# A change to a kernel

A Trainium2 kernel in raw Bass. Each change is traced through the code before it is run; then its result is given, and at the end why.

## The inputs

From the reference program:

~~~python
D_MODEL = 1024
BATCH = 1
SEQ = 256
DEPTH = 2
HEAD_DIM = 128
QBLOCK = 128
A_HEADS = 4
A_KV_RANK = 256
IDX_HEADS = 4
IDX_DIM = 64
DSA_TOPK = 256
B_HEADS = 4
CMP_LEN = 32
CMP_STRIDE = 16
SEL_BLOCK = 64
N_SEL = 8
WINDOW = 512
C_HEADS = 8
NUM_BUCKETS = 32
MAX_DISTANCE = 128
D_FF = 2816
N_EXPERTS = 8
TOP_K = 2
EXPERT_FF = 3584
RMS_EPS = 1e-6
NEG_BIG = -1e30
N_EVEN = (DEPTH + 1) // 2
N_ODD = DEPTH // 2
EVEN_SPLITS = (A_HEADS * HEAD_DIM, A_KV_RANK, IDX_HEADS * IDX_DIM, IDX_DIM, IDX_HEADS,
               B_HEADS * HEAD_DIM, 6 * HEAD_DIM, 3 * B_HEADS)
EVEN_IN = sum(EVEN_SPLITS)
MIX_EVEN = (A_HEADS + B_HEADS) * HEAD_DIM
MIX_ODD = C_HEADS * HEAD_DIM
kernel_name = 'hybrid_dsa_nsa_stickbreak_moe'
_drawn_inputs = setup_inputs
def setup_inputs(seed: int = 0) -> dict:
    key = jax.random.key(seed)
    ks = jax.random.split(key, 32)
    f32 = jnp.float32
    def nrm(k, shape, scale):
        return jax.random.normal(k, shape, f32) * scale
    def gain(k, shape):
        return 1.0 + 0.02 * jax.random.normal(k, shape, f32)
    hd = HEAD_DIM
    return {
        'x': nrm(ks[0], (BATCH, SEQ, D_MODEL), 1.0),
        'rel_bias': nrm(ks[1], (NUM_BUCKETS, A_HEADS + B_HEADS), 0.2),
        'ev_norm_mix': gain(ks[2], (N_EVEN, D_MODEL)),
        'ev_w_in': nrm(ks[3], (N_EVEN, D_MODEL, EVEN_IN), D_MODEL ** -0.5),
        'ev_kv_norm': gain(ks[4], (N_EVEN, A_KV_RANK)),
        'ev_w_uk': nrm(ks[5], (N_EVEN, A_KV_RANK, hd), A_KV_RANK ** -0.5),
        'ev_w_uv': nrm(ks[6], (N_EVEN, A_KV_RANK, hd), A_KV_RANK ** -0.5),
        'ev_cmp_pos': nrm(ks[7], (N_EVEN, 2, CMP_LEN, hd), 0.02),
        'ev_cmp_w1': nrm(ks[8], (N_EVEN, 2, CMP_LEN * hd, hd), (CMP_LEN * hd) ** -0.5),
        'ev_cmp_w2': nrm(ks[9], (N_EVEN, 2, hd, hd), hd ** -0.5),
        'ev_w_out': nrm(ks[10], (N_EVEN, MIX_EVEN, D_MODEL), MIX_EVEN ** -0.5),
        'ev_norm_ffn': gain(ks[11], (N_EVEN, D_MODEL)),
        'ev_w_gate': nrm(ks[12], (N_EVEN, D_MODEL, D_FF), D_MODEL ** -0.5),
        'ev_w_up': nrm(ks[13], (N_EVEN, D_MODEL, D_FF), D_MODEL ** -0.5),
        'ev_w_down': nrm(ks[14], (N_EVEN, D_FF, D_MODEL), D_FF ** -0.5),
        'od_norm_mix': gain(ks[15], (N_ODD, D_MODEL)),
        'od_w_qkv': nrm(ks[16], (N_ODD, D_MODEL, 3 * MIX_ODD), D_MODEL ** -0.5),
        'od_w_out': nrm(ks[17], (N_ODD, MIX_ODD, D_MODEL), MIX_ODD ** -0.5),
        'od_norm_ffn': gain(ks[18], (N_ODD, D_MODEL)),
        'od_w_router': nrm(ks[19], (N_ODD, D_MODEL, N_EXPERTS), D_MODEL ** -0.5),
        'od_w_gate': nrm(ks[20], (N_ODD, N_EXPERTS, D_MODEL, EXPERT_FF), D_MODEL ** -0.5),
        'od_w_up': nrm(ks[21], (N_ODD, N_EXPERTS, D_MODEL, EXPERT_FF), D_MODEL ** -0.5),
        'od_w_down': nrm(ks[22], (N_ODD, N_EXPERTS, EXPERT_FF, D_MODEL), EXPERT_FF ** -0.5),
        'final_norm': gain(ks[23], (D_MODEL,)),
    }
def setup_inputs(seed=0):
    import zlib
    import numpy as np
    out = dict(_drawn_inputs(seed))
    spreads = {}
    factors = {'ev_kv_norm': 8.0,
     'ev_cmp_pos': 4.459,
     'od_norm_ffn': 2.718,
     'final_norm': 8.401,
     'od_norm_mix': 3.641}
    for name, (base, spread) in spreads.items():
        noise = np.random.default_rng([zlib.crc32(name.encode()), seed]).standard_normal(out[name].shape)
        drawn = base * np.exp(spread * noise) if base else spread * noise
        out[name] = __import__('jax').numpy.asarray(drawn.astype(out[name].dtype))
    for name, factor in factors.items():
        out[name] = (out[name] * factor).astype(out[name].dtype)
    return out
~~~

## The kernel

This version passes the check below. Parts that the changes do not touch are left out, as marked.

~~~python
from contextlib import ExitStack
import numpy as np
import concourse.bass as bass
from concourse import mybir
F32 = mybir.dt.float32
F32R = mybir.dt.float32r
ALU = mybir.AluOpType
ACT = mybir.ActivationFunctionType
AX = mybir.AxisListType
P = 128
SEQ = 256
D = 1024
KD = D // P
T = SEQ // P
# ... lines 15 to 27 left out
NE = 8
EPS = 1e-6
NEG = -1e30
UNSEEN = -1e38
TAKEN = -3e38
# ... lines 33 to 91 left out
def build(nc, x_d, rel_bias, ev_norm_mix, ev_w_in, ev_kv_norm, ev_w_uk, ev_w_uv, ev_cmp_pos, ev_cmp_w1,
# ... lines 93 to 130 left out
    U_MOE = len(units)
# ... lines 132 to 134 left out
    U_END = U_MOE + NE * PER
# ... lines 136 to 143 left out
    def landed(n):
        if n < U_MOE:
            return landed_at[n]
        return slot_total[n % R] + 16 * len([m for m in range(U_MOE, n + 1) if m % R == n % R])
    def shape_of(n):
        if n < U_MOE:
            return units[n][1:]
        kind, c, _ = moe_order[(n - U_MOE) % PER]
        w = D if kind == "down" else MOE_CHUNKS[c][1]
        return UNIT // w, w
    def slot_of(n):
        return n % H if n < U_MOE else (n - U_MOE) % HM
    def frees_slot(n):
        if n < U_MOE:
            return n - H + 1
        if n >= U_MOE + HM:
# ... lines 160 to 162 left out
        return max(m for m in range(U_MOE) if slot_of(m) == slot_of(n)) + 1
    buckets_d = nc.inline_tensor(bucket_rows(), "bucket_rows").ap()
    diag_d = nc.dram_tensor("bias_by_distance", [CH, SEQ + P], F32).ap()
    with ExitStack() as ctx:
        def sb(name, shape, dt=F32):
            return ctx.enter_context(nc.sbuf_tensor(name, shape, dt))
# ... lines 169 to 174 left out
        work = sb("work", [P, 4, D])
# ... lines 176 to 186 left out
        xs_hi = nc.alloc_sbuf_tensor_at("xs_hi", [P, T, D], F32R, offset=arena_at)
        xs_lo = nc.alloc_sbuf_tensor_at("xs_lo", [P, T, D], F32R, offset=arena_at + 4 * KD * SEQ)
# ... lines 189 to 205 left out
        w2 = sb("w2", [P, 2, HD])
        pos_sb = sb("pos_sb", [CMP_LEN, 2, HD])
        posT = sb("posT", [P, 2, CMP_LEN])
        kv_gain = sb("kv_gain", [P, RANK])
        wr = sb("wr", [P, KD, NE])
        wr_hi = sb("wr_hi", [P, KD * NE + P], F32R)
        wr_lo = sb("wr_lo", [P, KD * NE + P], F32R)
        small = sb("small", [P, T, 16])
        gates = sb("gates", [P, T, 12])
        stat = sb("stat", [P, 8])
        hid = sb("hid", [NCP, 2 * HD])
        hidT = sb("hidT", [P, 2, NCP])
        ckT = sb("ckT", [P, NCP])
        cv = sb("cv", [NCP, HD])
        negmax = sb("negmax", [P, 2, 4])
        expsum = sb("expsum", [P, 2, 4])
        inv = sb("inv", [P, 2, 4])
        top8 = sb("top8", [P, 8])
        rlog = sb("rlog", [P, T, 16])
# ... lines 225 to 230 stand in the diff
        rpick = sb("rpick", [P, T, 16])
        rplace = sb("rplace", [P, T, 16])
        rcount = sb("rcount", [P, NE])
        most = sb("most", [1, 1])
        most_i = sb("most_i", [1, 1], mybir.dt.int32)
        iota = sb("iota", [P, P])
        before = sb("before", [P, P])
        place = sb("place", [P, T, P], F32R)
        placeT = sb("placeT", [P, SEQ], F32R)
        ones = sb("ones", [P, SEQ])
        root = sb("root", [P, 1])
        idle_sb = sb("idle_sb", [P, W], F32R)
        ps = ctx.enter_context(nc.psum_tensor("ps", [P, 8, W], F32))
        iqT = kv[:, 0:2 * SEQ].rearrange("p (b s) -> p b s", b=2)
        ikT = kv[:, 2 * SEQ:3 * SEQ]
        akT = kv[:, 3 * SEQ:4 * SEQ]
        skT = kv[:, 4 * SEQ:5 * SEQ]
        wkT = kv[:, 5 * SEQ:6 * SEQ]
        av = kv[:, 6 * SEQ:7 * SEQ].rearrange("p (t d) -> p t d", t=T)
# ... lines 250 to 253 left out
        def blk_part(part, j):
            first = (2 * part + j) * CMP_LEN * NCP
            return blk[:, first:first + CMP_LEN * NCP]
        def blk_window(part, j, place):
            first = ((2 * part + j) * CMP_LEN + place) * NCP
# ... lines 259 to 263 left out
        hankel = work[:, 2:4, :].rearrange("p a (b s) -> p (a b) s", s=SEQ)
# ... lines 265 to 276 left out
        xs_ready = sem("xs_ready")
# ... lines 278 to 339 left out
        router_max = sem("router_max")
        router_exp = sem("router_exp")
# ... lines 342 to 344 left out
        xs_hi_ready = sem("xs_hi_ready")
        xs_lo_ready = sem("xs_lo_ready")
        picks_ready = sem("picks_ready")
        places_done = sem("places_done")
        count_ready = sem("count_ready")
# ... lines 350 to 365 left out
        dve_chain = sem("dve_chain")
# ... lines 367 to 386 left out
        def logit_tile(b, n):
            return work[:, b % 2, :].rearrange("p (h s) -> p h s", h=4)[:, :, 0:n]
        def prob_tile(b, n):
            return work[:, 2 + b % 2, :].rearrange("p (h s) -> p h s", h=4)[:, :, 0:n]
# ... lines 391 to 412 left out
        def first_of(e):
            return U_MOE + e * PER
# ... lines 415 to 418 left out
        def dense_h(c):
            return hd if c % 2 else work[:, 2:4, :]
        def few(eng):
            eng.wait_ge(count_ready, 1)
            return eng.value_load(most_i[0:1, 0:1], min_val=0, max_val=SEQ) <= P
        @block.sync
        def _(sp):
# ... lines 426 to 442 left out
            for t in range(T):
                sp.wait_ge(out_ready, t + 1)
                sp.dma_start(out_d[0, P * t:P * t + P, :], work[:, t, :]).then_inc(out_stored, 16)
# ... lines 446 to 450 left out
        def _(pool):
# ... lines 452 to 454 left out
            pool.affine_select(out=ident[:], in_=ident[:], compare_op=ALU.not_equal, fill=1.0, base=0,
                               pattern=[[-1, P]], channel_multiplier=1).then_inc(ident_ready, 1)
            pool.wait_ge(flip_ready, 1)
            pool.affine_select(out=flip[:], in_=flip[:], compare_op=ALU.not_equal, fill=1.0, base=-(P - 1),
# ... lines 459 to 461 left out
            pool.memset(before[:], 1.0).then_inc(iota_ready, 1)
            pool.wait_ge(iota_ready, 2)
            pool.affine_select(out=before[:], in_=before[:], compare_op=ALU.is_gt, fill=0.0, base=0,
# ... lines 465 to 471 left out
            pool.affine_select(out=bias_kT[:], in_=bias_kT[:], compare_op=ALU.is_ge, fill=NEG, base=P,
                               pattern=[[0, 8], [-1, SEQ]], channel_multiplier=1).then_inc(bias_masked, 1)
            pool.wait_ge(gates_ready, 1)
            pool.affine_select(out=gates[:, 0, 0:BH], in_=gates[:, 0, 0:BH], compare_op=ALU.is_ge, fill=0.0,
                               base=-(CMP_LEN - 1), pattern=[[0, BH]], channel_multiplier=1)\
                .then_inc(gates_masked, 1)
            for i, t in enumerate((1, 0)):
                pool.wait_ge(idx_summed, i + 1)
                n = P * (t + 1)
                pool.affine_select(out=iscore[:, t, 0:n], in_=iscore[:, t, 0:n], compare_op=ALU.is_ge, fill=UNSEEN,
                                   base=P * t, pattern=[[-1, n]], channel_multiplier=1).then_inc(idx_masked, 1)
            pool.wait_ge(xs_ready, 2)
            pool.dma_start(gain[:, 0, :], row_to_all(gains[2])).then_inc(gain_loaded[2], 16)
            pool.wait_ge(xs_ready, 4)
            pool.dma_start(gain[:, 1, :], row_to_all(gains[3])).then_inc(gain_loaded[3], 16)
            pool.wait_ge(xs_ready, 6)
            pool.dma_start(gain[:, 0, :], row_to_all(gains[4])).then_inc(gain_loaded[4], 16)
            for b in range(NSTICK + 1):
                if b < NSTICK:
# ... lines 491 to 493 left out
                    pool.affine_select(out=lt, in_=lt, compare_op=ALU.is_gt, fill=1.0, base=0,
                                       pattern=[[0, 4], [-1, P]], channel_multiplier=1).then_inc(rest_masked, 1)
                if b:
# ... lines 497 to 499 left out
                    pool.affine_select(out=pt, in_=pt, compare_op=ALU.is_gt, fill=0.0, base=0,
                                       pattern=[[0, 4], [-1, P]], channel_multiplier=1).then_inc(stick_masked, 1)
        @block.scalar
        def _(act):
# ... lines 504 to 507 left out
            def split(n, e=None):
# ... lines 509 to 511 left out
                act.activation(unit(hi, n), unit(raw, n), ACT.Copy).then_inc(hi_ready, 1)
            def splits_to(n):
                while done[0] < n:
                    split(done[0])
                    done[0] += 1
            def norm_std(count, col=0, tile1=None):
                act.activation(root[:], root[:], ACT.Sqrt)
                if tile1 is not None:
                    for signal, value in tile1:
                        act.wait_ge(signal, value)
                    act.activation(work[:, 1, :], x[:, 1, :], ACT.Square, accum_out=stat[:, 1:2])\
# ... lines 523 to 525 left out
            def xT_high(i):
                for b in range(4):
                    act.wait_ge(xT_done, 4 * i + b + 1)
                    act.activation(xT_hi[:, 2 * b:2 * b + 2, :],
                                   ps[:, b, :].rearrange("p (k s) -> p k s", k=2), ACT.Copy)\
# ... lines 531 to 533 left out
            splits_to(1)
# ... lines 535 to 542 left out
            splits_to(2)
            act.wait_ge(diag_done, 1)
            act.activation(diag_sb[:], ps[0:CH, 7, 0:SEQ + P], ACT.Copy).then_inc(diag_copied, 1)
            splits_to(H)
            def projected(n, ahead=2):
                splits_to(n + ahead)
                act.wait_ge(units_used, n)
            projected(2)
            act.activation(iqT, score_psum(0, SEQ)[:, 0:2, :], ACT.Copy).then_inc(proj_copied, 1)
            act.activation(ikT, ps[:, 1, 0:SEQ], ACT.Copy).then_inc(proj_copied, 1)
            projected(4)
            act.activation(qT[:, 0:4, :], score_psum(2, SEQ), ACT.Copy).then_inc(proj_copied, 1)
            for a in range(4):
                act.wait_ge(bias_flipped, a + 1)
                act.activation(bias_kT[:, 2 * a:2 * a + 2, :], ps[:, 4 + a, :].rearrange("p (h s) -> p h s", h=2),
                               ACT.Copy).then_inc(bias_copied, 1)
            projected(6)
            act.activation(tok[:], ps[:, 4:6, :], ACT.Copy).then_inc(proj_copied, 1)
# ... lines 561 to 571 left out
            act.activation(qT[:, 4:8, :], score_psum(2, SEQ), ACT.Copy).then_inc(proj_copied, 1)
            act.wait_ge(latT_done, 1)
            act.activation(latT[:], ps[:, 4, :].rearrange("p (k s) -> p k s", k=2), ACT.Copy)\
                .then_inc(latT_copied, 1)
            projected(10, 1)
            act.activation(rawT, score_psum(0, SEQ)[:, 0:2, :], ACT.Copy).then_inc(proj_copied, 1)
            act.activation(kv[:, 4 * SEQ:6 * SEQ].rearrange("p (b s) -> p b s", b=2),
                           score_psum(0, SEQ)[:, 2:4, :], ACT.Copy).then_inc(proj_copied, 1)
            act.wait_ge(akv_done, 1)
            act.activation(akT, ps[:, 5, 0:SEQ], ACT.Copy).then_inc(akv_copied, 1)
            act.activation(av, ps[:, 5, SEQ:W].rearrange("p (t d) -> p t d", t=T), ACT.Copy).then_inc(akv_copied, 1)
            for j in range(2):
                act.wait_ge(blk_made, j + 1)
                act.activation(blk_part(0, j), work[:, 1, W * j:W * j + W], ACT.Copy).then_inc(blk_hi_ready, 1)
            splits_to(U_CMP + 3)
# ... lines 587 to 593 left out
            def copy_probT(b, n, bank):
                act.wait_ge(probT_done, b + 1)
                if n < P:
                    act.activation(probT[0:n, 0], ps[0:n, bank, :].rearrange("p (h q) -> p h q", h=4),
                                   ACT.Copy).then_inc(probT_copied, 1)
                else:
                    act.activation(probT[:, 0:n // P], ps[:, bank:bank + n // P, :].rearrange("p t (h q) -> p t h q", h=4),
                                   ACT.Copy).then_inc(probT_copied, 1)
            def heads_hi(g, heads, t, bank):
                act.activation(xT_hi[:, heads, P * t:P * t + P], ps[:, bank, :].rearrange("p (h q) -> p h q", h=4),
                               ACT.Copy).then_inc(oT_hi_ready, 1)
            exps(0)
            exps(1)
            splits_to(U_CMP + 4)
            for b in range(NBATCH):
                copy_probT(b, keys(b), 4)
                if b == 3:
                    act.wait_ge(ckv_done, 1)
                    act.activation(ckT[:, 0:NCMP], ps[:, 7, 0:NCMP], ACT.Copy).then_inc(ckv_copied, 1)
                    act.activation(cv[0:NCMP, :], ps[0:NCMP, 7, HD:2 * HD], ACT.Copy).then_inc(ckv_copied, 1)
# ... lines 614 to 622 left out
                if b < 3:
                    splits_to(U_CMP + 5 + b)
                if b == 2:
                    act.wait_ge(hidT_done, 1)
                    act.activation(hidT[:], ps[:, 7, 2 * HD:2 * HD + 2 * NCP].rearrange("p (j n) -> p j n", j=2),
                                   ACT.Copy).then_inc(hidT_copied, 1)
            splits_to(U_FFN + H - 1)
            def ffn(chunks, first):
                ends = bounds(chunks)
                total = len(ffn_order(chunks))
                def to(n):
                    splits_to(first + min(n, total))
                def hT_high(c, t):
                    w = chunks[c][1]
                    act.wait_ge(hT_done, T * c + t + 1)
                    act.activation(hT_hi[:, 0:w // P, P * t:P * t + P],
                                   ps[:, 7, 0:w].rearrange("p (j q) -> p j q", q=P), ACT.Copy)\
                        .then_inc(hT_hi_ready, 1)
                for c, (g_end, u_end, d_end) in enumerate(ends):
# ... lines 642 to 644 left out
                    for t in range(T):
# ... lines 646 to 648 left out
                        act.activation(work[:, 0, W * t:W * t + w], ps[:, 4 + (4 * c + t) % 3, 0:w], ACT.Silu)\
# ... lines 650 to 659 left out
            splits_to(U_QKV + H)
# ... lines 661 to 671 left out
            for g in range(6):
                if g >= 4:
                    sigmoids(g - 4)
                splits_to(U_QKV + 2 * g + 4)
                act.wait_ge(units_used, U_QKV + 2 * g + 2)
                if g < 2:
                    act.activation(qT[:, 4 * g:4 * g + 4, :], score_psum(2 * g, SEQ), ACT.Copy, scale=SCALE)\
                        .then_inc(proj_copied, 1)
                elif g < 4:
                    act.activation(bias_kT[:, 4 * g - 8:4 * g - 4, :], score_psum(2 * g, SEQ), ACT.Copy)\
                        .then_inc(proj_copied, 1)
                else:
                    act.activation(v1[:, :, W * (g - 4):W * (g - 4) + W], ps[:, 2 * g - 8:2 * g - 6, :], ACT.Copy)\
                        .then_inc(proj_copied, 1)
            splits_to(U_WO[1] + H)
            for b in range(NSTICK):
                t, g = STICK[b]
                copy_probT(NBATCH + b, P * (t + 1), 0)
                if b + 2 < NSTICK:
                    sigmoids(b + 2)
                act.wait_ge(pv_done, NBATCH + b + 1)
                heads_hi(4 + b, slice(4 * g, 4 * g + 4), t, 2 + b % 2)
# ... lines 694 to 708 stand in the diff
                    act.wait_ge(gathered, 2 * e + b + 1)
                    act.activation(xg_hi[:, 4 * b:4 * b + 4, :], ps[:, 4 + b, :].rearrange("p (k s) -> p k s", k=4),
                                   ACT.Copy).then_inc(xg_hi_ready, 1)
            def y_high(e):
                act.wait_ge(units_used, first_of(e + 1))
                act.activation(y_hi, ps[:, 0:2, :].rearrange("p a n -> p (a n)"), ACT.Copy).then_inc(y_hi_ready, 1)
            def silu(e, c):
                w = MOE_CHUNKS[c][1]
                act.wait_ge(units_used, first_of(e) + UP_AT[c])
                if e or c:
                    act.wait_ge(g_h_done, NCH * e + c)
                act.activation(work[:, 0, 0:w], ps[:, 4:4 + w // W, :].rearrange("p a n -> p (a n)"), ACT.Silu)\
                    .then_inc(g_silu_done, 1)
            def g_hT_high(e, s):
                act.wait_ge(g_hT_done, NSUB * e + s + 1)
                act.activation(hT_hi[:, :, hT_slot(NSUB * e + s)], ps[:, 7, :].rearrange("p (j q) -> p j q", q=P),
                               ACT.Copy).then_inc(g_hT_hi_ready, 1)
            fits = few(act)
            with act.If(fits):
                done[0] = U_MOE + HM
                gathered_high(0)
                for e in range(NE):
                    def used(k):
                        splits_to(min(first_of(e) + k + 3, U_END))
# ... lines 733 to 743 left out
                    act.activation(placeT[:], ps[:, 6, 0:SEQ], ACT.Copy).then_inc(placeT_ready, 1)
# ... lines 745 to 760 left out
                splits_to(U_END)
                y_high(NE - 1)
                act.wait_ge(scatter_added, 4 * NE - 2)
            with act.Else():
                def dense_pair(i, stop):
                    done = [HM]
                    def used(k):
                        while done[0] < min(k + 3, stop):
                            split(U_MOE + done[0], i)
                            done[0] += 1
                    for ep in range(2):
                        for c, (_, w) in enumerate(MOE_CHUNKS):
# ... lines 773 to 775 left out
                            for t in range(T):
                                act.activation(work[:, t, 0:w], ps[:, 4 + 2 * t:4 + 2 * t + w // W, :].rearrange(
                                    "p a n -> p (a n)"), ACT.Silu).then_inc(silu_done, 1)
                            for cd in ([c - 1] if c else []) + ([c] if c == NCH - 1 else []):
                                for b, s in enumerate(SUBS[cd]):
                                    used(PER * ep + DOWN_AT[cd] + 2 * b)
                                    act.wait_ge(hT_done, at(F_T + NSUB * ep + s + 1, i, 2 * NSUB))
                                    for t in range(T):
                                        ins = act.activation(hT_hi[:, :, P * t:P * t + P],
                                                             ps[:, 4 + t, :].rearrange("p (j q) -> p j q", q=P),
                                                             ACT.Copy)
# ... lines 787 to 794 left out
        def _(dve):
            chain = [0]
            def link(ins):
                chain[0] += 1
                ins.then_inc(dve_chain, 1)
                dve.wait_ge(dve_chain, chain[0])
            done = [0]
            def split(n, e=None):
                dve.wait_ge(hi_ready, at(n + 1, e, PAIR))
                dve.tensor_tensor(unit(lo, n), unit(raw, n), unit(hi, n).bitcast(F32), ALU.subtract)\
                    .then_inc(lo_ready, 1)
            def splits_to(n):
                while done[0] < n:
                    split(done[0])
                    done[0] += 1
            def rms(i, src, width, col, vcount):
                link(dve.tensor_tensor_reduce(work[:, 0, 0:width], src, src, 1.0, 0.0, ALU.mult, ALU.add,
                                              stat[:, col:col + 1]))
                dve.wait_ge(squares_done, i + 1)
                dve.tensor_scalar(stat[:, col:col + 2], stat[:, col:col + 2], 1.0 / width, EPS, ALU.mult, ALU.add)\
                    .then_inc(var_ready, 1)
                dve.wait_ge(std_ready, vcount)
                link(dve.reciprocal(stat[:, col + 2:col + 4], stat[:, col + 2:col + 4]))
            def norm(i, vcount):
                rms(i, x[:, 0, :], D, 0, vcount)
                dve.wait_ge(gain_loaded[i], 16)
                for t in range(T):
                    dve.scalar_tensor_tensor(out=work[:, t, :], in0=x[:, t, :], scalar=stat[:, 2 + t:3 + t],
                                             in1=gain[:, i % 2, :], op0=ALU.mult, op1=ALU.mult)\
                        .then_inc(xs_ready if i < 4 else out_ready, 1)
            def xT_low(i):
                for b in range(4):
                    dve.wait_ge(xT_hi_ready, 4 * i + b + 1)
                    dst = xT_lo[:, 2 * b:2 * b + 2, :]
                    dve.tensor_tensor(dst, ps[:, b, :].rearrange("p (k s) -> p k s", k=2),
# ... lines 830 to 835 stand in the diff
            dve.memset(ones[:], 1.0).then_inc(ones_ready, 1)
            dve.wait_ge(x_loaded, 16)
            norm(0, 1)
            splits_to(1)
            xT_low(0)
            splits_to(4)
            dve.wait_ge(proj_copied, 2)
            link(dve.tensor_copy(small[:], ps[:, 1, SEQ:SEQ + 32].rearrange("p (t n) -> p t n", t=T)))
            dve.tensor_scalar(small[:, :, 0:4], small[:, :, 0:4], 0.5, None, ALU.mult).then_inc(small_copied, 1)
            dve.wait_ge(pos_done, 1)
            dve.tensor_copy(posT[:], ps[:, 6, 0:2 * CMP_LEN].rearrange("p (j l) -> p j l", j=2)).then_inc(pos_copied, 1)
            splits_to(8)
            dve.wait_ge(proj_copied, 4)
            dve.wait_ge(xT_done, 4)
            for t in range(T):
                link(dve.tensor_tensor_reduce(work[:, 1, RANK * t:RANK * t + RANK], tok[:, t, 0:RANK],
                                              tok[:, t, 0:RANK], 1.0, 0.0, ALU.mult, ALU.add, stat[:, 4 + t:5 + t]))
            dve.tensor_scalar(stat[:, 4:6], stat[:, 4:6], 1.0 / RANK, EPS, ALU.mult, ALU.add).then_inc(var_ready, 1)
            def index_sum(i, t):
# ... lines 855 to 858 left out
                link(dve.tensor_scalar(dst, sc[:, 0, :], small[:, t, 0:1], None, ALU.mult))
                for h in range(1, 4):
                    ins = dve.scalar_tensor_tensor(out=dst, in0=sc[:, 2 * (h % 2) + h // 2, :],
                                                   scalar=small[:, t, h:h + 1], in1=dst, op0=ALU.mult, op1=ALU.add)
                    if h < 3:
                        link(ins)
                ins.then_inc(idx_summed, 1)
            def top_keys(i, t):
# ... lines 867 to 869 left out
                for r in range(TOPK // 8):
                    link(dve.max(top8[:], src))
                    link(dve.match_replace(topw[:, 0:n], top8[:], src, TAKEN))
                    src = topw[:, 0:n]
                link(dve.tensor_tensor(iscore[:, t, 0:n], topw[:, 0:n], iscore[:, t, 0:n], ALU.is_equal))
# ... lines 875 to 877 left out
            link(dve.reciprocal(stat[:, 6:8], stat[:, 6:8]))
            dve.wait_ge(small_loaded, 16 * 6)
            for t in range(T):
                dve.scalar_tensor_tensor(out=tok[:, t, 0:RANK], in0=tok[:, t, 0:RANK], scalar=stat[:, 6 + t:7 + t],
                                         in1=kv_gain[:], op0=ALU.mult, op1=ALU.mult).then_inc(lat_ready, 1)
            splits_to(10)
# ... lines 884 to 889 left out
            for j in range(2):
                both = work[:, 1, W * j:W * j + W].rearrange("p (l n) -> p l n", n=NCP)
                src = rawT[:, j, :].rearrange("p (n l) -> p l n", l=half)
                dve.memset(both[:, :, NCMP:NCP], 0.0)
                for a in range(2):
                    ins = dve.tensor_tensor(both[:, half * a:half * a + half, 0:NCMP], src[:, :, a:a + NCMP],
                                            posT[:, j, half * a:half * a + half].unsqueeze(2)
                                            .broadcast_to([P, half, NCMP]), ALU.add)
                ins.then_inc(blk_made, 1)
            for j in range(2):
                dve.wait_ge(blk_hi_ready, j + 1)
                dve.tensor_tensor(blk_part(1, j), work[:, 1, W * j:W * j + W], blk_part(0, j).bitcast(F32),
                                  ALU.subtract).then_inc(blk_ready, 1)
            splits_to(U_CMP + 3)
            def gelu():
                dve.wait_ge(units_used, U_CMP + 4)
                link(dve.tensor_copy(hid[:], ps[0:NCP, 7, 0:2 * HD]))
                link(dve.tensor_tensor(hid2, hid[:], hid[:], ALU.mult))
                link(dve.tensor_scalar(hid2, hid2, 0.044715, 1.0, ALU.mult, ALU.add))
                dve.tensor_tensor(hid2, hid2, hid[:], ALU.mult).then_inc(gelu_arg, 1)
                dve.wait_ge(gelu_exp, 1)
                link(dve.tensor_scalar(hid3, hid3, 1.0, None, ALU.add))
                link(dve.reciprocal(hid3, hid3))
                dve.tensor_tensor(hid[:], hid[:], hid3, ALU.mult).then_inc(hid_ready, 1)
            def logits(b):
# ... lines 915 to 918 left out
                link(dve.scalar_tensor_tensor(out=lt, in0=score_psum(2 * (b % 2), n), scalar=SCALE, in1=key_bias(b),
                                              op0=ALU.mult, op1=ALU.add))
                if kind == "dsa":
                    out_of = iscore[:, t, 0:n].unsqueeze(1).broadcast_to([P, 4, n])
                    link(dve.scalar_tensor_tensor(out=lt, in0=out_of, scalar=NEG, in1=lt, op0=ALU.mult, op1=ALU.add))
                dve.tensor_reduce(negmax[:, b % 2, :], lt, AX.X, ALU.max, negate=True).then_inc(logits_ready, 1)
            def normalise(b):
# ... lines 926 to 929 left out
                link(dve.reciprocal(iv, expsum[:, b % 2, :]))
                if kind != "dsa":
                    br = ("cmp", "sel", "win").index(kind)
                    link(dve.tensor_tensor(iv, iv, gates[:, t, 4 * br:4 * br + 4], ALU.mult))
                pt = prob_tile(b, n)
                dve.tensor_tensor(pt, pt, iv.unsqueeze(2).broadcast_to([P, 4, n]), ALU.mult)\
                    .then_inc(probs_ready, 1)
            def heads_lo(i, heads, t, bank):
                dve.wait_ge(oT_hi_ready, i + 1)
                dve.tensor_tensor(xT_lo[:, heads, P * t:P * t + P], ps[:, bank, :].rearrange("p (h q) -> p h q", h=4),
                                  xT_hi[:, heads, P * t:P * t + P].bitcast(F32), ALU.subtract).then_inc(oT_ready, 1)
# ... lines 941 to 945 left out
            splits_to(U_CMP + 4)
            for b in range(NBATCH):
# ... lines 948 to 956 left out
                if b < 3:
                    splits_to(U_CMP + 5 + b)
            def add_out(layer):
                for n in range(2):
                    splits_to(min(U_WO[layer] + 2 * n + 4, U_MOE))
                    dve.wait_ge(units_used, U_WO[layer] + 2 * n + 2)
                    for t in (1, 0):
                        xs = x[:, t, W * n:W * n + W]
                        ins = dve.tensor_tensor(xs, xs, ps[:, out_bank(layer, t, n), :], ALU.add)
                        if (t, n) == (1, 1):
                            ins.then_inc(x_added, 1)
                        else:
                            link(ins)
            add_out(0)
            splits_to(U_FFN + H - 1)
            norm(1, 3)
            xT_low(1)
            def ffn(chunks, first):
                ends = bounds(chunks)
                total = len(ffn_order(chunks))
                def to(n):
                    splits_to(first + min(n, total))
                def hT_low(c, t):
                    w = chunks[c][1]
                    dve.wait_ge(hT_hi_ready, T * c + t + 1)
                    dve.tensor_tensor(hT_lo[:, 0:w // P, P * t:P * t + P],
                                      ps[:, 7, 0:w].rearrange("p (j q) -> p j q", q=P),
                                      hT_hi[:, 0:w // P, P * t:P * t + P].bitcast(F32), ALU.subtract)\
                        .then_inc(hT_ready, 1)
                for c, (g_end, u_end, d_end) in enumerate(ends):
# ... lines 987 to 992 left out
                    for t in range(T):
# ... lines 994 to 997 left out
                        dve.tensor_tensor(work[:, 1, W * t:W * t + w], work[:, 0, W * t:W * t + w],
                                          ps[:, 4 + (4 * c + 2 + t) % 3, 0:w], ALU.mult).then_inc(h_done, 1)
# ... lines 1000 to 1004 left out
                for t in (1, 0):
                    for n in range(2):
                        xs = x[:, t, W * n:W * n + W]
                        ins = dve.tensor_tensor(xs, xs, ps[:, 2 * t + n, :], ALU.add)
# ... lines 1009 to 1013 left out
            splits_to(U_QKV + H - 1)
            norm(2, 4)
            xT_low(2)
            def sticks(b):
# ... lines 1018 to 1024 left out
                for h in range(4):
                    ins = dve.tensor_tensor_scan(pt[:, h, 0:n - 1][:, ::-1], lt[:, h, 1:n][:, ::-1],
                                                 ones[:, 0:n - 1], 1.0, ALU.mult, ALU.mult)
                link(ins)
                dve.wait_ge(beta_ready, b + 1)
                dve.tensor_tensor(pt, beta, pt, ALU.mult).then_inc(sticks_done, 1)
            splits_to(U_QKV + 10)
            sticks(0)
            splits_to(U_QKV + 12)
            sticks(1)
            splits_to(U_WO[1] + H)
            for b in range(NSTICK):
                if b and b + 1 < NSTICK:
                    sticks(b + 1)
                t, g = STICK[b]
                heads_lo(4 + b, slice(4 * g, 4 * g + 4), t, 2 + b % 2)
            add_out(1)
            norm(3, 5)
            dve.wait_ge(wr_hi_ready, 1)
# ... lines 1044 to 1077 stand in the diff
                                            ALU.is_equal, ALU.mult)
                ins.then_inc(place_ready, 1)
            def gathered_low(e):
                for b in range(2):
                    dve.wait_ge(xg_hi_ready, 2 * e + b + 1)
                    dst = slice(4 * b, 4 * b + 4)
                    dve.tensor_tensor(xg_lo[:, dst, :], ps[:, 4 + b, :].rearrange("p (k s) -> p k s", k=4),
                                      xg_hi[:, dst, :].bitcast(F32), ALU.subtract).then_inc(xg_ready, 1)
            def y_low(e):
                dve.wait_ge(y_hi_ready, e + 1)
                dve.tensor_tensor(y_lo, ps[:, 0:2, :].rearrange("p a n -> p (a n)"), y_hi.bitcast(F32), ALU.subtract)\
                    .then_inc(y_ready, 1)
            def add_scattered(i, e):
                dve.wait_ge(scattered, 4 * e + i + 1)
                t = scatter_tile(i, e)
                xs = x[:, t, W * (i % 2):W * (i % 2) + W]
                dve.scalar_tensor_tensor(out=xs, in0=ps[:, scatter_bank(i, e), :], scalar=rgate[:, t, e:e + 1],
                                         in1=xs, op0=ALU.mult, op1=ALU.add).then_inc(scatter_added, 1)
            def multiply(e, c):
                w = MOE_CHUNKS[c][1]
                dve.wait_ge(units_used, first_of(e) + UP_AT[c] + KD * w // UNIT)
                dve.wait_ge(g_silu_done, NCH * e + c + 1)
                if e or c:
                    dve.wait_ge(g_hT_done, NSUB * e + SUBS[c][0])
                dve.tensor_tensor(work[:, 1, 0:w], work[:, 0, 0:w],
                                  ps[:, 2:2 + w // W, :].rearrange("p a n -> p (a n)"), ALU.mult).then_inc(g_h_done, 1)
            def g_hT_low(e, s):
                dve.wait_ge(g_hT_hi_ready, NSUB * e + s + 1)
                dst = hT_slot(NSUB * e + s)
                dve.tensor_tensor(hT_lo[:, :, dst], ps[:, 7, :].rearrange("p (j q) -> p j q", q=P),
# ... lines 1108 to 1113 stand in the diff
                done[0] = U_MOE + HM
                gathered_low(0)
                for e in range(NE):
                    def used(k):
                        splits_to(min(first_of(e) + k + 2, U_END))
                    if e:
                        used(0)
                        y_low(e - 1)
                    used(GATE_AT[1])
                    multiply(e, 0)
                    if e:
                        add_scattered(0, e - 1)
                    used(GATE_AT[1] + 2)
                    g_hT_low(e, 0)
                    if e:
                        add_scattered(1, e - 1)
                    used(UP_AT[1])
                    if e:
                        add_scattered(2, e - 1)
# ... lines 1133 to 1159 left out
                splits_to(U_END)
# ... lines 1161 to 1164 left out
            with dve.Else():
                def dense_pair(i, stop):
                    done = [HM]
                    def used(k):
                        while done[0] < min(k + 2, stop):
                            split(U_MOE + done[0], i)
                            done[0] += 1
                    for ep in range(2):
                        for c, (_, w) in enumerate(MOE_CHUNKS):
# ... lines 1174 to 1177 left out
                            for t in range(T):
                                dve.tensor_tensor(dense_h(c)[:, t, 0:w], work[:, t, 0:w],
                                                  ps[:, 4 + 2 * t:4 + 2 * t + w // W, :].rearrange("p a n -> p (a n)"),
                                                  ALU.mult).then_inc(h_done, 1)
                            for cd in ([c - 1] if c else []) + ([c] if c == NCH - 1 else []):
                                for b, s in enumerate(SUBS[cd]):
                                    used(PER * ep + DOWN_AT[cd] + 2 * b)
                                    dve.wait_ge(hT_hi_ready, at(F_T + NSUB * ep + s + 1, i, 2 * NSUB))
                                    for t in range(T):
                                        ins = dve.tensor_tensor(hT_lo[:, :, P * t:P * t + P],
                                                                ps[:, 4 + t, :].rearrange("p (j q) -> p j q", q=P),
                                                                hT_hi[:, :, P * t:P * t + P].bitcast(F32),
                                                                ALU.subtract)
# ... lines 1191 to 1193 left out
                        for t in range(T):
                            gate = rgate[:, t, 2 * i + ep:2 * i + ep + 1] if isinstance(i, int) \
                                else rgate[:, t, bass.ds(i * 2 + ep, 1)]
                            for m in range(2):
                                xs = x[:, t, W * m:W * m + W]
                                ins = dve.scalar_tensor_tensor(out=xs, in0=ps[:, 2 * t + m, :], scalar=gate, in1=xs,
                                                               op0=ALU.mult, op1=ALU.add)
# ... lines 1201 to 1208 left out
        def _(pe):
# ... lines 1210 to 1248 left out
            def transpose_x(i):
                for t in range(T):
                    pe.wait_ge(xs_ready, 2 * i + t + 1)
                    for b in range(4):
                        for k in range(2):
                            o = k * SEQ + t * P
                            ins = pe.transpose(ps[:, b, o:o + P], work[:, t, P * (2 * b + k):P * (2 * b + k) + P], ident[:])
# ... lines 1256 to 1259 left out
            def keep_busy(count, bank):
                for _ in range(count):
                    pe.matmul(ps[:, bank, :], idle_sb[:, 0:P], idle_sb[:], start=True, stop=True)
            pe.wait_ge(idle_ready, 1)
            keep_busy(24, 6)
# ... lines 1265 to 1317 left out
            def compress(i):
                if i == 0:
                    keep_busy(12, 6)
# ... lines 1321 to 1377 left out
            for b in range(NBATCH):
                kind, t = BATCH[b]
                n, g = keys(b), GROUP[b]
                if b == 2:
                    keep_busy(8, 5)
# ... lines 1383 to 1393 left out
                if b in (1, 4):
                    keep_busy(7, 6 + g % 2)
# ... lines 1396 to 1413 left out
            keep_busy(15, 5)
            transpose_x(1)
            def ffn(chunks, first):
# ... lines 1417 to 1443 left out
                def transpose_h(c, t):
# ... lines 1445 to 1450 left out
                    for j in range(nj):
                        ins = pe.transpose(ps[:, 7, P * j:P * j + P], work[:, 1, W * t + j:W * t + w:nj], ident[:])
# ... lines 1453 to 1481 left out
            keep_busy(38, 5)
# ... lines 1483 to 1525 left out
                                        skip_group_check=True)
                ins.then_inc(pv_done, 1)
            project_out(1, 2, 1)
            for u in range(3):
                project_out(1, u, 0)
            for t in (1, 0):
                project_out(1, 3, t)
            keep_busy(15, 3)
            transpose_x(3)
            pe.wait_ge(wr_ready, 1)
            for k in range(KD):
                if k % 4 == 0:
                    features(3, k // 4)
                window = slice(NE * k, NE * k + P)
                ins = three(ps[:, 4, 0:SEQ], wr_hi[:, window], wr_lo[:, window], xT_hi[:, k, :], xT_lo[:, k, :],
                            k == 0, k == KD - 1)
            ins.then_inc(logitT_done, 1)
            pe.wait_ge(logitT_copied, 1)
            for t in range(T):
# ... lines 1545 to 1563 stand in the diff
                    out = ps[:, 4 + k // 4, P * (k % 4):P * (k % 4) + P]
                    for t in range(T):
                        for part in (xs_hi, xs_lo):
                            ins = pe.matmul(out, part[:, t, P * k:P * k + P], place[:, t, :], start=(t == 0 and part is xs_hi),
                                            stop=(t == T - 1 and part is xs_lo))
                    if k % 4 == 3:
                        ins.then_inc(gathered, 1)
            def scatter(i, e):
                if i == 0:
                    pe.wait_ge(y_ready, e + 1)
                    pe.wait_ge(placeT_ready, e + 1)
                elif e < NE - 1:
                    pe.wait_ge(scatter_added, 4 * e + i)
                cols = slice(W * (i % 2), W * (i % 2) + W)
                t = scatter_tile(i, e)
                to_tok = placeT[:, P * t:P * t + P]
                out = ps[:, scatter_bank(i, e), :]
                pe.matmul(out, to_tok, y_hi[:, cols], start=True, stop=False)
                pe.matmul(out, to_tok, y_lo[:, cols], start=False, stop=True).then_inc(scattered, 1)
# ... lines 1583 to 1614 left out
                    for jj in range(2):
                        j = 2 * (q % 2) + jj
                        for m in range(2):
                            cols = slice(W * m, W * m + W)
                            ins = three(ps[:, m, :], hT_hi[:, j, rows], hT_lo[:, j, rows], wh[:, jj, cols],
                                        wl[:, jj, cols], s == 0 and j == 0, s == NSUB - 1 and j == 3)
                    ins.then_inc(units_used, 1)
            def g_transpose_h(e, s, c):
                pe.wait_ge(g_h_done, NCH * e + c + 1)
                if NSUB * e + s:
                    pe.wait_ge(g_hT_ready, NSUB * e + s)
                f = W * (s - SUBS[c][0])
                for j in range(4):
                    ins = pe.transpose(ps[:, 7, P * j:P * j + P], work[:, 1, f + j:f + W:4], ident[:])
                ins.then_inc(g_hT_done, 1)
            def transpose_place(e):
                if e:
                    pe.wait_ge(scatter_added, 4 * e)
                for t in range(T):
# ... lines 1634 to 1640 stand in the diff
                    pe.wait_ge(xg_ready, 2 * e + 2)
                    gate(e, 0, 0, 1)
                    up(e, 0, 0, 1)
                    if e:
                        scatter(0, e - 1)
                    gate(e, 1, 0, 1)
                    g_transpose_h(e, 0, 0)
                    if e:
                        scatter(1, e - 1)
                    gate(e, 1, 2, 3)
                    if e:
                        scatter(2, e - 1)
                    up(e, 1, 0, 1)
                    if e:
                        scatter(3, e - 1)
                    up(e, 1, 2, 3)
                    down(e, 0, 0, 1)
                    transpose_place(e)
                    gate(e, 2, 0, 1)
# ... lines 1660 to 1676 left out
                keep_busy(9, 6)
# ... lines 1678 to 1750 left out
~~~

## The check

Each version is built for the chip and then run in the instruction-level simulator with its race detector on. The run must end, and the outputs must be finite and agree with the reference within bounds. A version can fail by a data race, a semaphore race, a deadlock, NaN or inf, wrong values, a read of memory that it has not written, or a refusal by the build. The simulator fills memory that was never written with NaN and refuses most reads of bytes that still belong to an earlier tile.

## Change 1, to the kernel above

~~~diff
--- before.py
+++ after.py
@@ -225,6 +225,7 @@
         rsel = sb("rsel", [P, T, 16])
         rexp = sb("rexp", [P, T, NE])
         rtop = sb("rtop", [P, T, 8])
+        rtop8 = sb("rtop8", [P, T, 8])
         rneg = sb("rneg", [P, T])
         rsum = sb("rsum", [P, T])
         rgate = sb("rgate", [P, T, 16])
@@ -694,15 +695,17 @@
             splits_to(U_MOE)
             norm_std(5, tile1=[(x_added, 3)])
             act.activation(wr_hi[:, 0:KD * NE], wr[:].rearrange("p k e -> p (k e)"), ACT.Copy).then_inc(wr_hi_ready, 1)
+            for t in range(T):
+                act.wait_ge(xs_ready, 6 + t + 1)
+                act.activation(xs_hi[:, t], work[:, t, :], ACT.Copy).then_inc(xs_hi_ready, 1)
             xT_high(3)
             act.activation(root[:], root[:], ACT.Exp)
-            splits_to(U_MOE + 1)
             act.wait_ge(logitT_done, 1)
             act.activation(rlogT, ps[0:NE, 4, 0:SEQ], ACT.Copy).then_inc(logitT_copied, 1)
+            splits_to(U_MOE + 1)
+            act.wait_ge(router_max, 1)
             for t in range(T):
-                act.wait_ge(router_max, t + 1)
                 act.activation(rexp[:, t], rlog[:, t, 0:NE], ACT.Exp, bias=rneg[:, t:t + 1]).then_inc(router_exp, 1)
-                act.activation(xs_hi[:, t], work[:, t, :], ACT.Copy).then_inc(xs_hi_ready, 1)
             splits_to(U_MOE + HM)
             def gathered_high(e):
                 for b in range(2):
@@ -830,6 +833,8 @@
                                       xT_hi[:, 2 * b:2 * b + 2, :].bitcast(F32), ALU.subtract).then_inc(xT_ready, 1)
             dve.memset(idle_sb[:].bitcast(F32), 0.0).then_inc(idle_ready, 1)
             dve.memset(root[:], 1.0)
+            for part, fill in ((rlog, TAKEN), (rtop, TAKEN), (rgate, 0.0), (rpick, 0.0), (rplace, 0.0)):
+                dve.memset(part[:], fill)
             for part in (wr_hi, wr_lo):
                 dve.memset(part[:, KD * NE:].bitcast(F32), 0.0)
             dve.memset(blk[:, 4 * CMP_LEN * NCP:].bitcast(F32), 0.0)
@@ -1044,34 +1049,26 @@
             dve.tensor_tensor(wr_lo[:, 0:KD * NE], wr[:].rearrange("p k e -> p (k e)"),
                               wr_hi[:, 0:KD * NE].bitcast(F32), ALU.subtract).then_inc(wr_ready, 1)
             xT_low(3)
-            link(dve.memset(rlog[:], TAKEN))
-            link(dve.memset(placeT[:].bitcast(F32), 0.0))
-            link(dve.memset(rtop[:], TAKEN))
-            link(dve.memset(rgate[:], 0.0))
-            link(dve.memset(rpick[:], 0.0))
-            link(dve.memset(rplace[:], 0.0))
-            splits_to(U_MOE + 1)
+            def xs_low(t):
+                dve.wait_ge(xs_hi_ready, t + 1)
+                dve.tensor_tensor(xs_lo[:, t], work[:, t, :], xs_hi[:, t].bitcast(F32), ALU.subtract)\
+                    .then_inc(xs_lo_ready, 1)
+            xs_low(0)
             dve.wait_ge(logit_done, 1)
+            link(dve.tensor_copy(rlog[:, :, 0:NE], ps[:, 4, SEQ:SEQ + T * NE].rearrange("p (t e) -> p t e", t=T)))
             for t in range(T):
-                link(dve.tensor_copy(rlog[:, t, 0:NE], ps[:, 4, SEQ + NE * t:SEQ + NE * t + NE]))
-                link(dve.max(top8[:], rlog[:, t]))
-                link(dve.tensor_copy(rtop[:, t, 0:2], top8[:, 0:2]))
-                dve.tensor_scalar(rneg[:, t:t + 1], top8[:, 0:1], -1.0, None, ALU.mult).then_inc(router_max, 1)
-                link(dve.match_replace(rsel[:, t], rtop[:, t], rlog[:, t], UNSEEN))
-                link(dve.tensor_tensor(rpick[:, t, 0:NE], rsel[:, t, 0:NE], rlog[:, t, 0:NE], ALU.not_equal))
-                dve.wait_ge(router_exp, t + 1)
-                gt = rgate[:, t, 0:NE]
-                link(dve.tensor_tensor(gt, rexp[:, t], rpick[:, t, 0:NE], ALU.mult))
-                link(dve.tensor_reduce(rsum[:, t:t + 1], gt, AX.X, ALU.add))
-                link(dve.reciprocal(rsum[:, t:t + 1], rsum[:, t:t + 1]))
-                dve.tensor_scalar(gt, gt, rsum[:, t:t + 1], None, ALU.mult).then_inc(picks_ready, 1)
-            dve.wait_ge(xs_hi_ready, T)
-            dve.tensor_tensor(xs_lo[:], work[:, 0:T, :], xs_hi[:].bitcast(F32), ALU.subtract).then_inc(xs_lo_ready, 1)
+                ins = dve.max(rtop8[:, t], rlog[:, t])
+            link(ins)
+            link(dve.tensor_copy(rtop[:, :, 0:2], rtop8[:, :, 0:2]))
+            for t in range(T):
+                ins = dve.match_replace(rsel[:, t], rtop[:, t], rlog[:, t], UNSEEN)
+            link(ins)
+            dve.tensor_tensor(rpick[:, :, 0:NE], rsel[:, :, 0:NE], rlog[:, :, 0:NE], ALU.not_equal)\
+                .then_inc(picks_ready, 1)
+            dve.tensor_scalar(rneg[:], rtop8[:, :, 0], -1.0, None, ALU.mult).then_inc(router_max, 1)
+            xs_low(1)
             dve.wait_ge(places_done, 1)
-            link(dve.tensor_copy(rplace[:, :, 0:NE], ps[:, 4, 16:32].rearrange("p (t e) -> p t e", t=T)))
-            link(dve.tensor_copy(rcount[:], ps[:, 4, 32:40]))
-            link(dve.tensor_reduce(most[:], rcount[0:1, :], AX.X, ALU.max))
-            dve.tensor_copy(most_i[:], most[:]).then_inc(count_ready, 1)
+            link(dve.tensor_copy(rplace[:, :, 0:NE], ps[:, 6, 16:32].rearrange("p (t e) -> p t e", t=T)))
             def make_place(e):
                 for t in range(T):
                     ins = dve.tensor_scalar(place[:, t, :], iota[:], rplace[:, t, e:e + 1], rpick[:, t, e:e + 1],
@@ -1108,6 +1105,16 @@
                                   hT_hi[:, :, dst].bitcast(F32), ALU.subtract).then_inc(g_hT_ready, 1)
             dve.wait_ge(iota_ready, 3)
             make_place(0)
+            link(dve.tensor_copy(rcount[:], ps[:, 6, 32:40]))
+            link(dve.tensor_reduce(most[:], rcount[0:1, :], AX.X, ALU.max))
+            dve.tensor_copy(most_i[:], most[:]).then_inc(count_ready, 1)
+            splits_to(U_MOE + 1)
+            dve.wait_ge(router_exp, T)
+            gt = rgate[:, :, 0:NE]
+            link(dve.tensor_tensor(gt, rexp[:], rpick[:, :, 0:NE], ALU.mult))
+            link(dve.tensor_reduce(rsum[:], gt, AX.X, ALU.add))
+            link(dve.reciprocal(rsum[:], rsum[:]))
+            link(dve.tensor_tensor(gt, gt, rsum[:].unsqueeze(2).broadcast_to([P, T, NE]), ALU.mult))
             splits_to(U_MOE + HM)
             fits = few(dve)
             with dve.If(fits):
@@ -1545,19 +1552,20 @@
                 first = SEQ + NE * t
                 ins = pe.transpose(ps[:, 4, first:first + NE], rlogT[:, P * t:P * t + P], ident[0:NE, 0:NE])
             ins.then_inc(logit_done, 1)
-            keep_busy(14, 5)
-            pe.wait_ge(picks_ready, 2)
+            keep_busy(7, 5)
+            pe.wait_ge(picks_ready, 1)
             pe.wait_ge(iota_ready, 3)
             pk = [rpick[:, t, 0:NE] for t in range(T)]
-            pe.matmul(ps[:, 4, 16:24], before[:], pk[0], start=True, stop=True)
-            pe.matmul(ps[:, 4, 24:32], before[:], pk[1], start=True, stop=False)
-            pe.matmul(ps[:, 4, 24:32], ones[:, 0:P], pk[0], start=False, stop=True)
-            pe.matmul(ps[:, 4, 32:40], ones[:, 0:P], pk[0], start=True, stop=False)
-            pe.matmul(ps[:, 4, 32:40], ones[:, 0:P], pk[1], start=False, stop=True).then_inc(places_done, 1)
+            pe.matmul(ps[:, 6, 16:24], before[:], pk[0], start=True, stop=True)
+            pe.matmul(ps[:, 6, 24:32], before[:], pk[1], start=True, stop=False)
+            pe.matmul(ps[:, 6, 24:32], ones[:, 0:P], pk[0], start=False, stop=True)
+            pe.matmul(ps[:, 6, 32:40], ones[:, 0:P], pk[0], start=True, stop=False)
+            pe.matmul(ps[:, 6, 32:40], ones[:, 0:P], pk[1], start=False, stop=True).then_inc(places_done, 1)
+            keep_busy(5, 5)
             def gather(e):
                 pe.wait_ge(place_ready, e + 1)
                 if e == 0:
-                    pe.wait_ge(xs_lo_ready, 1)
+                    pe.wait_ge(xs_lo_ready, T)
                 else:
                     pe.wait_ge(g_silu_done, NCH * e)
                 for k in range(KD):
@@ -1634,7 +1642,7 @@
                     ins = pe.transpose(ps[:, 6, P * t:P * t + P], place[:, t, :].bitcast(F32), ident[:])
                 ins.then_inc(placeT_done, 1)
             gather(0)
-            keep_busy(22, 7)
+            keep_busy(8, 7)
             fits = few(pe)
             with pe.If(fits):
                 for e in range(NE):
~~~

### Trace

1. Hunks in order.
 - A new SBUF tensor `rtop8` [P, T, 8].
 - ACT: the `xs_hi` copies move ahead of `xT_high(3)` and wait on `xs_ready` 7 and 8. `splits_to(U_MOE + 1)` moves after the `rlogT` copy. There is one `router_max` wait, then two exponentials.
 - DVE prologue: memsets of `rlog`, `rtop`, `rgate`, `rpick`, `rplace`, without a link.
 - DVE router: work for both tiles is merged, `xs_low(t)` is split in two, places are read from bank 6, and the `placeT` memset is dropped.
 - DVE after `make_place(0)`: the count (bank 6, `count_ready`), the split and the gate normalisation.
 - PE: `picks_ready` 1 instead of 2, places in bank 6, `xs_lo_ready` T, shorter `keep_busy` runs.

2. `rtop8` adds 2*8*4 = 64 bytes per partition. The growth is small and no total can be formed. Its first writes are the two `dve.max(rtop8[:, t], rlog[:, t])`, eight outputs each from 16 inputs, and `link(ins)` follows the second. The Trainium skill (VectorE) says a same-engine read-after-write needs a semaphore although a DRAIN occurs. The Trainium skill (PSUM) calls the VectorE queue strict FIFO, so the second max's increment stands behind the first. Both `rtop8` rows are covered before the linked copy to `rtop[:, :, 0:2]`.

3. Are the early memsets complete, and do they last until the router? Each buffer has its own `sb` allocation. The printed router code uses columns 0:NE of `rlog` and columns 0:2 of `rtop`, leaving the TAKEN padding. Dozens of `link` waits and all of the layers' DVE work come between the memsets and the router. Padding rlog[8:16] = -3e38 is below every logit, so max sees the eight logits first. Columns 2:8 of `rtop` match only padding. This closes.

4. Does dropping the `placeT` memset leave unwritten bytes? `transpose_place` writes `ps[:, 6, P * t:P * t + P]` for t = 0, 1, which is 256 columns on 128 partitions. ACT then does `act.activation(placeT[:], ps[:, 6, 0:SEQ], ...)`, the whole tensor. `scatter` waits on `placeT_ready`. Every byte is written before the first printed read.

5. Can ACT wait for ever at its new copies? For t = 0 it waits on `xs_ready` 7. `norm(0)` to `norm(2)` give 6, and `norm(3)` gives 7 and 8. `norm(3)` needs `std_ready`, which `norm_std(5, ...)` supplies earlier on ACT. DVE next waits on `wr_hi_ready`, which ACT issues before the copies. `xT_low(3)` needs `xT_hi_ready`, which follows the copies on ACT. Then `xs_low(0)` needs `xs_hi_ready` 1, given already. No cycle.

6. Is the arena under `xs_hi` and `xs_lo` free this early? Previously `xs_hi` was written after `router_max`, so after the router matmuls. What shares the arena is in left-out lines. Users from the attention phase are finished: `add_out(1)` waits `units_used` for its final projection units, and `xs_ready` 7 comes after it, so PE has read the attention operands and the preceding weights. Between `xs_ready` 7 and the old write point the printed accesses are to `work`, `wr_*`, `xT_*`, `rlogT` and weight unit U_MOE. `wr_*` are `sb` tensors. `rlogT` and `xT_*` have their definitions left out. If one lay in the arena the new order would break it, but nothing printed says so. The dense fallback may also need `xT_*` to survive the old `xs` writes, though its reads are left out.

7. Are the sources in `work` still intact for `xs_low`? ACT and DVE both only read work[:, 0] and work[:, 1] here, and PE transposes read them too. The next writers are `silu` into work[:, 0] and `multiply` into work[:, 1], or the dense SiLU into both. ACT reaches these after `few(act)`, meaning `count_ready` 1, which DVE increments after both `xs_low` calls. `multiply` is later still on DVE. PE transposes of `work` precede `logit_done` on a queue whose matmuls complete in order. This closes.

8. `rlog` copy: `ps[:, 4, SEQ:SEQ + T * NE]` is columns 256:272 as [P, 2, 8]. The transposes fill 256:264 and 264:272, and `logit_done` is on the second. PE then runs `keep_busy(7, 5)` in bank 5, so no collision with DVE in bank 4. The copy is linked before the maxima.

9. Selection: `match_replace` for t = 0, 1 reads linked `rtop`, and the second is linked. `rpick` is formed as [P, 2, 8] and increments `picks_ready` to 1. PE's `pe.wait_ge(picks_ready, 1)` therefore covers both tiles. `rneg` reads `rtop8[:, :, 0]`, a [P, 2] view with step 8, into [P, 2], and increments `router_max` to 1. Both exponentials need only that: biases `rneg[:, 0:1]` and `rneg[:, 1:2]` are both written, and `rlog` was linked. `router_exp` reaches 2.

10. Places in bank 6: is the bank idle? The earlier attention reads of PSUM lie before `add_out(1)` in the dependency order, and the printed code between there and here uses banks 0 to 5. The first group 16:24 is opened and closed by one matmul. Group 24:32 starts then accumulates, followed by 32:40. The Trainium skill (PSUM) says a start clears the whole bank's bits, so interleaved groups would break. Here each group ends before the next starts, so the sums hold.

11. Does PE collide with the bank 6 reads? `rplace` is copied after `places_done`, while PE does `keep_busy(5, 5)`. `rcount` is copied after `make_place(0)`, when PE may be in `gather(0)` (banks 4 and 5) or `keep_busy(8, 7)`. The next bank 6 write in the printed code is `transpose_place(0)`, inside the branch after `few(pe)`, which waits on `count_ready`. That increment stands after `link(dve.tensor_copy(rcount[:], ps[:, 6, 32:40]))`. The new late read is closed by that line.

12. `gather(0)`: it waits on `place_ready` 1 and `xs_lo_ready` 2. `xs_low(0)` and `xs_low(1)` give exactly 2, each behind its `xs_hi_ready`. Bank 4's DVE read of logits was linked before `picks_ready`. `place` reads `rplace` (linked) and `rpick`; the latter is ordered by DVE's `places_done` wait, since PE produced that only after `picks_ready`.

13. Can the moved splits deadlock? ACT splits U_MOE after the `rlogT` copy, then waits on `router_max`. DVE reaches `router_max` before its own split U_MOE, and nothing there needs that split. DVE then waits on `hi_ready` for U_MOE, already issued by ACT, and on `router_exp` 2, which ACT issues before `splits_to(U_MOE + HM)`. Should later raw buffers need DVE's `lo_ready`, DVE is free to run U_MOE onward. The left-out part of ACT's `split` is the same in both versions, and its order of units is unchanged.

14. Does `few` deadlock? DVE increments `count_ready` before the splits and its own `few(dve)`. Before that it needs `places_done`, `iota_ready` and `xs_hi_ready`, none of which depends on the branch.

15. Gates: `gt` [P, 2, 8] = `rexp` * `rpick`, linked; the reduction over X gives `rsum` [P, 2], linked; reciprocal linked; then multiplied by `rsum[:].unsqueeze(2).broadcast_to([P, T, NE])`, the form `normalise` uses, linked. Shapes agree, operands are SBUF fp32. Columns 8:16 stay at 0.0. `add_scattered` and the dense path come later on DVE. Selected gates divide by the same sum as before, so values are kept.

16. Weighing: no fault follows from a printed line. The riskiest access is the earlier `xs_hi` write, closed for attention data by `xs_ready` 7 standing after `add_out(1)`, with left-out views as the residue. The late bank 6 count read is closed by `count_ready`. The forecast is that the version passes.

Verdict before the run: it passes the check (chance of passing: 87 in 100).

### Result

The version passed the check. It also gave the right result on a Trainium2 chip.

## Why change 1 passed

A near version failed with a data race:

~~~text
PsumBankConflict: PSUM bank conflict (core 0): PE WRITE(ps) and the earlier DVE READ(ps) both use PSUM bank 4, partitions 0-31, and nothing orders them: the earlier instruction is DVE instruction #309 and engine PE is only synchronized with DVE instructions through #308.
Prior Instruction I-4226 : DVE TensorCopy out=[dt.float32@rcount_set:[[8, 128], [1, 8]]] in=[dt.float32@ps_set+2080:[[4096, 128], [1, 8]]]  update:S[dve_chain]++1
[cut]
~~~

From that version to this one:

~~~diff
--- before.py
+++ after.py
@@ -1069,5 +1069,5 @@
             xs_low(1)
             dve.wait_ge(places_done, 1)
-            link(dve.tensor_copy(rplace[:, :, 0:NE], ps[:, 4, 16:32].rearrange("p (t e) -> p t e", t=T)))
+            link(dve.tensor_copy(rplace[:, :, 0:NE], ps[:, 6, 16:32].rearrange("p (t e) -> p t e", t=T)))
             def make_place(e):
                 for t in range(T):
@@ -1106,5 +1106,5 @@
             dve.wait_ge(iota_ready, 3)
             make_place(0)
-            link(dve.tensor_copy(rcount[:], ps[:, 4, 32:40]))
+            link(dve.tensor_copy(rcount[:], ps[:, 6, 32:40]))
             link(dve.tensor_reduce(most[:], rcount[0:1, :], AX.X, ALU.max))
             dve.tensor_copy(most_i[:], most[:]).then_inc(count_ready, 1)
@@ -1557,9 +1557,9 @@
             pe.wait_ge(iota_ready, 3)
             pk = [rpick[:, t, 0:NE] for t in range(T)]
-            pe.matmul(ps[:, 4, 16:24], before[:], pk[0], start=True, stop=True)
-            pe.matmul(ps[:, 4, 24:32], before[:], pk[1], start=True, stop=False)
-            pe.matmul(ps[:, 4, 24:32], ones[:, 0:P], pk[0], start=False, stop=True)
-            pe.matmul(ps[:, 4, 32:40], ones[:, 0:P], pk[0], start=True, stop=False)
-            pe.matmul(ps[:, 4, 32:40], ones[:, 0:P], pk[1], start=False, stop=True).then_inc(places_done, 1)
+            pe.matmul(ps[:, 6, 16:24], before[:], pk[0], start=True, stop=True)
+            pe.matmul(ps[:, 6, 24:32], before[:], pk[1], start=True, stop=False)
+            pe.matmul(ps[:, 6, 24:32], ones[:, 0:P], pk[0], start=False, stop=True)
+            pe.matmul(ps[:, 6, 32:40], ones[:, 0:P], pk[0], start=True, stop=False)
+            pe.matmul(ps[:, 6, 32:40], ones[:, 0:P], pk[1], start=False, stop=True).then_inc(places_done, 1)
             keep_busy(5, 5)
             def gather(e):
~~~

The riskiest place is the count read. DVE now does `link(dve.tensor_copy(rcount[:], ps[:, 6, 32:40]))` after `make_place(0)`, whose last instruction increments `place_ready`. PE's `gather(0)` waits on `place_ready` 1 and `xs_lo_ready` 2, and then writes `ps[:, 4 + k // 4, ...]`, banks 4 and 5. Nothing orders it after the count read.

In the near version the counts lay in bank 4. The message names the read by its output `rcount_set` and its input `ps_set+2080`: 4 * 512 + 32 = 2080, which is bank 4, column 32. PE was synchronised only through #308, one short of the read, #309. The printed part of the message identifies the PE write only as one to `ps` in bank 4, partitions 0-31; it is likely the first matmul of `gather(0)`. Disjoint columns would not help: the Trainium skill (PSUM) says two engines must be kept apart by bank and quadrant, not by address.

With the counts in bank 6, `gather(0)` and `keep_busy(8, 7)` use banks 4, 5 and 7. The next printed PE write to bank 6, in `transpose_place(0)`, follows `few(pe)`, which waits on `count_ready`; that increment comes after the linked read. The `rplace` read was safe in either bank, since it is linked before `place_ready`.

The trace in hindsight. The forecast was right. Step 11 decided it: it put the late `rcount` read beside `gather(0)` in banks 4 and 5 and closed bank 6 with `count_ready`. No step's conclusion is false, but step 6's list of printed accesses is short: after `xs_ready` 7, `norm(3)` still reads `x` and `gain` for tile 1, and the router writes `rlog`, `rtop` and `rneg`.

Step 16 ranked the earlier `xs_hi` write as riskiest; the near version's failure came from the count read's bank instead.

Step 6 rested on left-out lines for what shares the arena with `xs_hi` and `xs_lo`, and step 13 on ACT's partly omitted `split`. The pass settles both doubts for the simulator's run of this version; the chip's right result is reported separately. Which branch of `few` ran is not printed, so the dense fallback's reads in step 6 stay unsettled.

To carry over. When a PSUM read is moved behind the increment that releases another engine, check every bank that engine reads or writes next, by bank and quadrant rather than by column, and find the later signal that protects the bank being read.
